# A change to a kernel

A Trainium2 kernel in Tile for eight cores. Each change is traced through the code before it is run; then its result is given, and at the end why.

## The inputs

From the reference program:

~~~python
D_MODEL = 1024
BATCH = 1
SEQ = 256
DEPTH = 2
N_META = 16
CHUNK = 128
PAD = CHUNK
ROPE_THETA = 10000.0
EPS = 1e-6
LB_FLOOR = 1e-30
RET_HEADS = 4
RET_DK = 128
RET_DV = 256
HG_HEADS = 8
HG_DK = 128
HG_DV = 128
DA_HEADS = 8
DA_DH = 64
DA_DV = 2 * DA_DH
N_BRANCH = 3
BRANCH_WIDTH = 1024
D_FF = 2816
CONV_W = 3
Q_BLOCK = 128
MASK_VALUE = -1e30
RET_QK_W = RET_HEADS * RET_DK
RET_V_W = RET_HEADS * RET_DV
HG_K_W = HG_HEADS * HG_DK
HG_V_W = HG_HEADS * HG_DV
DA_QK_W = DA_HEADS * 2 * DA_DH
DA_V_W = DA_HEADS * DA_DV
IN_SPLITS = (RET_QK_W, RET_QK_W, RET_V_W, RET_V_W, HG_K_W, HG_K_W, HG_V_W, HG_V_W, DA_QK_W, DA_QK_W, DA_V_W, N_BRANCH * D_MODEL)
IN_WIDTH = sum(IN_SPLITS)
F32 = jnp.float32
kernel_name = 'hybrid_retention_hgrn2_diffattn_block'
_drawn_inputs = setup_float32
def setup_float32(seed: int = 0) -> dict:
    key = jax.random.key(0)
    ks = jax.random.split(key, 16)
    def nrm(k, shape, scale):
        return jax.random.normal(k, shape, F32) * scale
    return {
        'x': nrm(ks[0], (BATCH, SEQ, D_MODEL), 1.0),
        'meta': nrm(ks[1], (N_META, D_MODEL), 1.0),
        'norm_mix_g': 1.0 + nrm(ks[2], (DEPTH, D_MODEL), 0.02),
        'w_in': nrm(ks[3], (DEPTH, D_MODEL, IN_WIDTH), D_MODEL ** -0.5),
        'w_branch': nrm(ks[4], (DEPTH, N_BRANCH, BRANCH_WIDTH, D_MODEL), BRANCH_WIDTH ** -0.5),
        'w_out': nrm(ks[5], (DEPTH, D_MODEL, D_MODEL), D_MODEL ** -0.5),
        'hg_lb': nrm(ks[6], (DEPTH, HG_K_W), 0.1),
        'da_lambda': nrm(ks[7], (DEPTH, 4, DA_DH), 0.1),
        'da_subln_g': 1.0 + nrm(ks[8], (DEPTH, DA_DV), 0.02),
        'norm_ffn_g': 1.0 + nrm(ks[9], (DEPTH, D_MODEL), 0.02),
        'w_ffn_in': nrm(ks[10], (DEPTH, D_MODEL, 2 * D_FF), D_MODEL ** -0.5),
        'ffn_conv_w': nrm(ks[11], (DEPTH, CONV_W, 2 * D_FF), CONV_W ** -0.5),
        'ffn_conv_b': nrm(ks[12], (DEPTH, 2 * D_FF), 0.01),
        'w_ffn_out': nrm(ks[13], (DEPTH, D_FF, D_MODEL), D_FF ** -0.5),
        'norm_final_g': 1.0 + nrm(ks[14], (D_MODEL,), 0.02),
    }
def setup_float32(seed=0):
    import zlib
    import numpy as np
    out = dict(_drawn_inputs(seed))
    spreads = {}
    factors = {'da_subln_g': 4.753,
     'norm_ffn_g': 2.723,
     'ffn_conv_b': 5.683,
     'norm_final_g': 8.311,
     'hg_lb': 8.0}
    for name, (base, spread) in spreads.items():
        noise = np.random.default_rng([zlib.crc32(name.encode()), seed]).standard_normal(out[name].shape)
        drawn = base * np.exp(spread * noise) if base else spread * noise
        out[name] = __import__('jax').numpy.asarray(drawn.astype(out[name].dtype))
    for name, factor in factors.items():
        out[name] = (out[name] * factor).astype(out[name].dtype)
    return out
def setup_inputs():
    return {k: jnp.asarray(v).astype(jnp.bfloat16) for k, v in setup_float32(0).items()}
~~~

## The kernel

This version passes the check below. Parts that the changes do not touch are left out, as marked.

~~~python
import contextlib
import math
import numpy as np
import concourse.bass as bass
from concourse import mybir
T = 272
T0 = 14
DEPTH = 4
TOL = 150
BIAS = {"hg": 0, "da": 1500, "re": 3000, "rqk": 0}
NM = 16
TILES = [(0, 128), (128, 128), (256, 16)]
LEV = [1, 2, 4, 8, 16, 32, 64, 128, 256]
AX = ("core_a", "core_b", "hbm")
BF = mybir.dt.bfloat16
F32 = mybir.dt.float32
AF = mybir.ActivationFunctionType
OP = mybir.AluOpType
AXL = mybir.AxisListType
def input_shard_spec():
    return {
        "w_branch": (None, None, None, AX),
        "w_out": (None, None, AX),
        "w_ffn_out": (None, None, AX),
        "hg_lb": (None, AX),
    }
def _constants():
# ... lines 28 to 30 left out
    def rope(d):
        inv = 10000.0 ** (-np.arange(0, d, 2, dtype=np.float64) / d)
        ang = inv[:, None] * t[None, :]
        c, s = np.cos(ang), np.sin(ang)
        n = 128 // d
        return (
            np.concatenate([c, c] * n, 0),
            np.concatenate([s, s] * n, 0),
        )
    c1, s1 = rope(128)
    c2, s2 = rope(64)
# ... lines 42 to 50 left out
    hm = np.tile(m, (4, 1, 1)).astype(bf)
# ... lines 52 to 54 left out
        c0 = 0
# ... lines 56 to 64 left out
    def __init__(self, rec, kind, shape, dt, name):
        self.rec, self.kind, self.shape, self.dt, self.name = rec, kind, shape, dt, name
        self.real = None
        self.log = []
        self.uses = 0
        self.slot = None
    def __getitem__(self, idx):
        return View(self, (("idx", idx),), _box(self.shape, idx))
class View:
    def __init__(self, buf, chain, box):
        self.buf, self.chain, self.box = buf, chain, box
    def __getitem__(self, idx):
        return View(self.buf, self.chain + (("idx", idx),), self.box)
    def _m(self, name, *a, **k):
        return View(self.buf, self.chain + ((name, a, k),), self.box)
    def rearrange(self, *a, **k):
        return self._m("rearrange", *a, **k)
    def unsqueeze(self, *a, **k):
        return self._m("unsqueeze", *a, **k)
    def broadcast_to(self, *a, **k):
        return self._m("broadcast_to", *a, **k)
    def real(self):
        x = self.buf.real
        for c in self.chain:
            x = x[c[1]] if c[0] == "idx" else getattr(x, c[0])(*c[1], **c[2])
        return x
# ... lines 91 to 103 left out
def _hit(a, b):
    return all(x[0] < y[1] and y[0] < x[1] for x, y in zip(a, b))
def _res(x):
    return x.real() if isinstance(x, View) else x
class Dyn(View):
    def __init__(self, base, fn):
        super().__init__(base.buf, base.chain, base.box)
        self.fn = fn
    def real(self):
        return self.fn()
def _tile(a, kw):
    up = lambda n: 32 if n <= 32 else 64 if n <= 64 else 128
    k = kw.get("rhs", a[1] if len(a) > 1 else None)
    size = lambda v: v.box[0][1] - v.box[0][0]
    return (up(size(k)), up(size(a[0])))
class Op:
    __slots__ = ("alts", "preds", "succs", "bufs", "prio", "fin", "n", "lat", "bias", "dma", "pre", "pace", "send", "post", "tile")
LAT = {("PE", "S"): 197, ("PE", "V"): 197, ("S", "S"): 143, ("S", "V"): 142, ("V", "V"): 127, ("V", "S"): 128,
       ("S", "G"): 170, ("V", "G"): 155, ("PE", "PE"): 0}
WR = ("out", "accum_out")
class Rec:
    def __init__(self, engines, cap, filler):
        self.eng, self.cap, self.filler = engines, cap, filler
        self.ops, self.group = [], None
        self.slots = {}
    def buf(self, kind, shape, dt, name):
        return Buf(self, kind, list(shape), dt, name)
    def op(self, alts, reads, writes, lat=130, bias=0):
        o = Op()
        o.dma, o.pre, o.pace, o.send, o.tile = 0, 0, False, False, None
        o.alts, o.preds, o.succs, o.bufs, o.n, o.lat, o.bias = alts, set(), [], set(), len(self.ops), lat, bias
# ... lines 135 to 149 left out
        return o
    def dma_op(self, eng, run, reads, writes, cost, bias, issue=420, pre=650, post=1000, paced=False):
        o = self.op([(eng, issue, run)], reads, writes, lat=pre + cost + post, bias=bias)
        o.post = post
        o.dma, o.pre, o.pace = cost, pre, paced
        return o
    def _split(self, a, kw):
        r, w = [], []
        for i, x in enumerate(a):
            (w if i == 0 else r).append(x)
        for k, x in kw.items():
            (w if k in WR else r).append(x)
        return r, w
# ... lines 163 to 175 left out
    def _issue(self, nme, meth, a, kw):
# ... lines 177 to 187 left out
        return getattr(e, meth)(*a2, **k2)
    def begin(self):
        self.group = []
    def end(self):
        g, self.group = self.group, None
        r, w, c = [], [], 0
        for spec, meth, a, kw, cost in g:
            r1, w1 = self._split(a, kw)
            r += r1
            w += w1
            c += cost
        def run():
            for spec, meth, a, kw, cost in g:
                i = self._issue(spec, meth, a, kw)
            return i
        o = self.op([(g[0][0], c, run)], r, w)
        l = [_tile(x[2], x[3]) for x in g]
        o.tile = (l[0], l[-1], sum(x != y for x, y in zip(l, l[1:])))
# ... lines 206 to 218 left out
        slot, uses, fin = {}, {}, {}
        dma, end = 0.0, 0.0
# ... lines 221 to 224 left out
        held, loads, tile = {}, [], [(128, 128)]
        cols = {}
        def rate(t):
            k = int((t + 1774) // 3413)
            if cols.get(k - 1, 0) < 3060:
                return 0.833
            return 0.513 if cols.get(k - 2, 0) >= 3060 else 0.42
        def spend(t, c):
            k = int((t + 1774) // 3413)
            cols[k] = cols.get(k, 0) + c
# ... lines 235 to 339 left out
        for o, e, fn, nf, slots, after in plan:
# ... lines 341 to 350 left out
def kernel(tc, ins, outs):
# ... lines 352 to 361 left out
    with contextlib.ExitStack() as es:
# ... lines 363 to 370 left out
        NPS, NTF, NTB = 7, 12, 13
        fil = pp.tile([128, 512], F32, name="fil")
        fil_src = cp.tile([128, T], BF, name="fil_src")
        def filler(n):
            for _ in range(n):
                nc.tensor.matmul(fil[:, 0:128], lhsT=fil_src[:, 0:128], rhs=fil_src[:, 0:128], start=True, stop=True)
        R = Rec({"PE": nc.tensor, "V": nc.vector, "S": nc.scalar, "G": nc.gpsimd, "SY": nc.sync},
                {"ps": NPS, "tf": NTF, "tb": NTB}, filler)
        def alloc(kind, i):
            if kind == "ps":
                t = pp.tile([128, 512], F32, name=f"ps{i}")
                return {F32: t, BF: t[:].bitcast(BF)}
            return cp.tile([128, T], F32 if kind == "tf" else BF, name=f"{kind}{i}")
        def D(shape, dt, name):
            b = R.buf(None, shape, dt, name)
            b.real = cp.tile(list(shape), dt, name=name)
            return b
        def tf():
            return R.buf("tf", (128, T), F32, "tf")
        def tb():
            return R.buf("tb", (128, T), BF, "tb")
        def ps(dt=F32):
            return R.buf("ps", (128, 512 if dt == F32 else 1024), dt, "ps")
        def tt(out, a, b, op, n=T, fast=False, eng="V"):
            c = (70 + (0.52 if fast else 1.04) * n, 90 + 2.1 * n)
            R(eng, "tensor_tensor", out=out, in0=a, in1=b, op=op, cost=tuple(c[0] if x == "V" else c[1] for x in eng.split("|")))
        def ts(out, a, s1, op0, s2=None, op1=None, n=T, eng="V"):
            ap_ = isinstance(s1, View)
            cv = 70 + 60 * ap_ + (1.04 if a.buf.kind == "ps" else 0.52 if a.buf.dt == F32 else 0.26) * n
            kw = dict(out=out, in0=a, scalar1=s1, scalar2=s2, op0=op0)
            if op1 is not None:
                kw["op1"] = op1
            R(eng, "tensor_scalar", cost=tuple(cv if x == "V" else 120 + 2.7 * n for x in eng.split("|")), **kw)
        def stt(out, a, s, b, op0, op1, n=T):
            R("V", "scalar_tensor_tensor", out=out, in0=a, scalar=s, in1=b, op0=op0, op1=op1, cost=80 + 1.04 * n)
        def act(out, a, f, n=T, **kw):
            c = (52 if a.buf.kind == "ps" else 93) + 0.833 * n + sum(93 if isinstance(v, View) else 0 for v in kw.values())
            R("S", "activation", out, a, f, cost=c, **kw)
        def copy(out, a, n=T, eng="V|S"):
            R(eng, "copy", out=out, in_=a, cost=tuple(70 + 1.04 * n if x == "V" else 52 + 0.833 * n for x in eng.split("|")))
        def mm(out, lhsT, rhs, start, stop, n=T, least=26, **kw):
            R("PE", "matmul", out, lhsT=lhsT, rhs=rhs, start=start, stop=stop, skip_group_check=True,
              cost=0.5 * max(n, least), **kw)
        def tr(out, a, idn, n=128):
            R("PE", "transpose", out, a, idn, cost=0.5 * max(n, 16))
        def memset(x, v, eng="V", n=T):
            R(eng, "memset", x, v, cost=60 + 0.5 * n)
        def dma(out, src, cost=1500, eng="SY", bias=0, paced=False, after=None):
            def run():
                return R.eng[eng].dma_start(out=_res(out), in_=_res(src() if callable(src) else src))
            R.dma_op(eng, run, [src, after], [out], cost, bias, issue=1000 if eng == "G" else 420, paced=paced)
# ... lines 422 to 425 left out
        mats = D((128, 4, 128), BF, "mats")
        sm = D((8, 128), BF, "sm")
        cs = D((128, 4, T), BF, "cs")
        hm = D((128, 6, 32), BF, "hm")
# ... lines 430 to 434 left out
        ident, causal = mats[:, 0, :], mats[:, 3, :]
# ... lines 436 to 450 left out
        def load_pid():
            nonlocal pid
            pid = nc.sync.partition_id()
# ... lines 454 to 459 left out
        def aselect(out, src, op, fill):
            R("G", "affine_select", out=out, in_=src, pattern=[[-1, 128]], compare_op=op, fill=fill, base=0, channel_multiplier=1,
              cost=240)
            R.ops[-1].bias = 60000 if op == OP.is_equal else 30000
# ... lines 464 to 476 left out
        wbuf = {}
        for nm in ("hgf", "hgq", "daq", "dak", "rqk", "hgg", "reg", "mg0", "mg1", "mg2"):
            wbuf[nm] = D((128, 8, 128), BF, f"w_{nm}")
        wbuf["v"] = D((128, 8, 384), BF, "w_v")
        wbuf["f"] = D((128, 2, 8, 352), BF, "w_f")
        W = [dict(wbuf) for _ in range(2)]
# ... lines 483 to 486 left out
        def load_win(l):
            wi = ins["w_in"][l]
            def piece(dst, off):
                for a in ((0, 8),) if l == 0 else ((0, 4), (4, 8)):
                    dma(dst[:, a[0]:a[1]], lambda a=a: wi[128 * a[0]:128 * a[1], bass.ds(off(), 128)].rearrange("(k p) n -> p k n", p=128),
                        182 * (a[1] - a[0]), paced=l == 1)
            base = {"hgf": 4096, "hgq": 3072, "daq": 7168, "dak": 8192, "hgg": 6144, "reg": 2048,
                    "mg0": 10240, "mg1": 11264, "mg2": 12288}
            for nm in ("hgf", "hgq", "daq", "dak"):
                piece(W[l][nm][:], lambda b=base[nm]: pid * 128 + b)
            wv = W[l]["v"]
            piece(wv[:, :, 0:128], lambda: pid * 128 + 5120)
            piece(wv[:, :, 128:256], lambda: pid * 128 + 9216)
            piece(wv[:, :, 256:384], lambda: pid * 128 + 1024)
            piece(W[l]["rqk"][:], lambda: (pid % 2) * 512 + (pid // 2) * 128)
            for nm in ("hgg", "reg", "mg0", "mg1", "mg2"):
                piece(W[l][nm][:], lambda b=base[nm]: pid * 128 + b)
        def load_rest(l):
            for n in (1, 2, 0):
                dma(W[l]["b"][:, n], ins["w_branch"][l, n].rearrange("(p k) n -> p k n", k=8), 800, paced=True)
            dma(W[l]["o"][:, :], ins["w_out"][l].rearrange("(p k) n -> p k n", k=8), 800, paced=True)
            src = ins["w_ffn_out"][l].rearrange("(r c) n -> c r n", c=352)
            for i, n in ((0, 128), (1, 128), (2, 96)):
                for a in ((0, 4), (4, 8)):
                    dma(W[l]["2"][0:n, i, a[0]:a[1]], src[128 * i:128 * i + n, a[0]:a[1]], 182 * (a[1] - a[0]) * n // 128, paced=True)
        def load_wf(l):
            for h in range(2):
                for a in (0, 4):
                    dma(W[l]["f"][:, h, a:a + 4], lambda h=h, a=a: ins["w_ffn_in"][l, 128 * a:128 * a + 512, bass.ds(pid * 352 + 2816 * h, 352)].rearrange(
                        "(k p) n -> p k n", p=128), 1100, paced=True)
        load_win(0)
        dma(cs[:], cs_d[:, :, :], 850)
        dma(hm[:], hm_d[:, :, :], 270)
        dma(lamt[:].rearrange("p l a d -> p (l a d)"), ins["da_lambda"][:, :, :].flatten().rearrange("(p f) -> p f", p=1), 10, "G")
        dma(dec[:], lambda: dec_d[bass.ds(pid // 2, 1)].rearrange("a p q -> (a p) q"), 400)
# ... lines 522 to 524 left out
        for h in range(2):
            dma(cvr[h * 6:h * 6 + 6, 0:352],
                lambda h=h: ins["ffn_conv_w"][:, :, bass.ds(pid * 352 + 2816 * h, 352)].rearrange("l j n -> (l j) n"), 50)
            dma(cvr[12 + h * 2:14 + h * 2, 0:352], lambda h=h: ins["ffn_conv_b"][:, bass.ds(pid * 352 + 2816 * h, 352)], 50)
        load_rest(0)
        load_wf(0)
        ones_f = D((128, T), F32, "ones_f")
        memset(ones_f[:], 1.0)
        epsb = D((128, 1), F32, "epsb")
        memset(epsb[:], 1e-6)
        vt = [D((128, 384), BF, f"vt{j}") for j in range(3)]
        ret_at = D((128, 432), BF, "ret_at")
        wt = D((128, 432), BF, "wt")
        hD = D((128, 3, 128), BF, "hD")
        hO = D((128, 160), BF, "hO")
        q0, q1 = D((128, T), BF, "q0"), D((128, T), BF, "q1")
        q2 = D((128, 48), BF, "q2")
        ub = [D((128, 2 + T), BF, f"u{i}") for i in range(6)]
        for tl in (vt[2], ret_at, wt, hD, q0, q1, q2):
            memset(tl[:], 0.0, "G", 512)
        for u in ub:
            memset(u[:, 0:2], 0.0, "G", 2)
        smT = D((128, 8), F32, "smT")
        p = ps(BF)
        tr(p[:, 0:8], sm[:, :], mats[0:8, 0, 0:8], 8)
        R.ops[-1].bias = 50000
        copy(smT[:], p[:, 0:8], 8)
        D_Hg = D((128, 8, T), BF, "Hg")
        D_r, D_r2, D_rc = D((128, T), F32, "rstd"), D((128, T), F32, "rstd2"), D((128, 2), F32, "rcol")
        F = D((128, 9, T), BF, "F")
        rs = D((128, 2, 2), F32, "rs")
        sk = [F[:, 4 * i:4 * i + 4].rearrange("p a b -> p (a b)") for i in range(3 - 1)] + [F[:, 8]]
        mk = D((128, 16), F32, "mk")
        rq = D((128, 1), F32, "rq")
        R("V", "tensor_reduce", out=mk[:], in_=ident.rearrange("p (t a) -> p t a", a=8), axis=AXL.X, op=OP.add, cost=210)
        for i, xt in enumerate((x0, x1)):
            act(sk[i][:, 0:1024], xt[:], AF.Square, 1024, accum_out=rs[:, i, 0:1])
        act(sk[2][:, 0:128], xq[:], AF.Square, 128, accum_out=rq[:])
        for xt, (o, n) in zip((x0, x1, x2), TILES):
            for hf in range(2):
                p = ps(BF)
                R.begin()
                for k in range(4):
                    kk = 4 * hf + k
                    tr(p[:, 128 * k:128 * k + n], xt[0:n, 128 * kk:128 * kk + 128], mats[0:n, 0, 0:n], n)
                R.end()
                if o == 128 and hf == 1:
                    for k in range(4):
                        act(D_Hg[:, 4 + k, o:o + n], p[:, 128 * k:128 * k + n], AF.Copy, n, scale=smT[:, 4 + k:5 + k])
                    continue
                tt(D_Hg[:, 4 * hf:4 * hf + 4, o:o + n], p[:, 0:512].rearrange("p (k t) -> p k t", k=4)[:, :, 0:n],
                   smT[:, 4 * hf:4 * hf + 4].unsqueeze(2).broadcast_to([128, 4, n]), OP.mult, 4 * n)
        act(rs[:, :, 1], rs[:, :, 0], AF.Ln, 2, scale=1.0 / 1024, bias=epsb[:])
        act(D_rc[:], rs[:, :, 1], AF.Exp, 2, scale=-0.5)
        pr, dr = ps(), tf()
        for j in range(2):
            act(dr[:, 128 * j:128 * j + 128], ident, AF.Copy, 128, scale=D_rc[:, j:j + 1])
        R.begin()
        for j in range(2):
            mm(pr[:, 128 * j:128 * j + 128], ones_f[:, 0:128], dr[:, 128 * j:128 * j + 128], True, True, 512)
        R.end()
        copy(D_r[:, 0:256], pr[:, 0:256], 256)
        pr2, dr2 = ps(), tf()
        ts(dr2[:, 0:16], mk[:], rq[:], OP.mult, n=16)
        mm(pr2[:, 0:16], ones_f[:, 0:128], dr2[:, 0:16], True, True, 100)
        act(dr2[:, 16:32], pr2[:, 0:16], AF.Ln, 16, scale=1.0 / 1024, bias=epsb[:])
        act(D_r[:, 256:272], dr2[:, 16:32], AF.Exp, 16, scale=-0.5)
        p = ps(BF)
        R.begin()
        for xt, (o, n) in zip((x0, x1, x2), TILES):
            tr(p[:, o:o + n], Dyn(xt[0:n, :], lambda xt=xt, n=n: xt.real[0:n, :].rearrange("p (k d) -> p k d", k=8)[:, bass.ds(po_reg, 1), :].rearrange(
                "p a d -> p (a d)")), mats[0:n, 0, 0:n], n)
        R.end()
        copy(hown[:], p[:, 0:T])
        smT2 = D((128, 16), F32, "smT2")
        p = ps(BF)
        tr(p[:, 0:16], sm2[:, :], mats[0:16, 0, 0:16])
        copy(smT2[:], p[:, 0:16], 16)
        cz, sel2 = D((48, 16), F32, "cz"), D((48, 16), F32, "sel2")
        memset(cz[:], 0.0, "V", 16)
        memset(sel2[:], 0.0, "V", 16)
        for a in (0, 32):
            copy(cz[a:a + 16, :], mats[a:a + 16, 3, a:a + 16], 16, "V")
            copy(sel2[a:a + 16, :], mats[a:a + 16, 0, a:a + 16], 16, "V")
        lbc = D((128, 2, 3), F32, "lbc")
        for i, v in enumerate((1e-30, 1.0, -1.0)):
            memset(lbc[:, 0, i:i + 1], v, "V", 1)
        lt = D((128, 4), F32, "lt")
        tt(lt[:, 0:1], smT2[:, 1:2], smT2[:, 0:1], OP.subtract, 1)
        ts(lt[:, 0:1], lt[:, 0:1], -43.0, OP.max, n=1)
        act(lt[:, 1:2], lt[:, 0:1], AF.Exp, 1, scale=-1.0)
        ts(lt[:, 1:2], lt[:, 1:2], 1.0, OP.add, n=1)
        R("V", "reciprocal", out=lt[:, 2:3], in_=lt[:, 1:2], cost=70)
        ts(lbc[:, 1, 0:1], lt[:, 2:3], 1e-30, OP.max, n=1)
        ts(lbc[:, 1, 1:2], lt[:, 2:3], -1.0, OP.mult, 1.0, OP.add, n=1)
        ts(lbc[:, 1, 2:3], lt[:, 2:3], 1.0, OP.mult, -1.0, OP.add, n=1)
        lami = [0.8 - 0.6 * math.exp(-0.3 * l) for l in range(2)]
        lp = D((1, 2, 2, 64), F32, "lp")
        tt(lp[:], lamt[:, :, 0:4:2, :], lamt[:, :, 1:4:2, :], OP.mult, 256)
        ls, nl1 = D((1, 4), F32, "ls"), D((1, 2), F32, "nl1")
        R("V", "tensor_reduce", out=ls[:], in_=lp[:].rearrange("p a b c -> p (a b) c"), axis=AXL.X, op=OP.add, cost=340)
        act(ls[:], ls[:], AF.Exp, 4)
        nlam, sub = D((128, 2), F32, "nlam"), D((128, 2), F32, "sub")
        for l in range(2):
            stt(nl1[:, l:l + 1], ls[:, 2 * l + 1:2 * l + 2], -lami[l], ls[:, 2 * l:2 * l + 1], OP.add, OP.subtract, 1)
            ts(sub[:, l:l + 1], smT2[:, 2 + l:3 + l], 1.0 - lami[l], OP.mult, n=1)
        p = ps()
        mm(p[:, 0:2], ones_f[0:1, 0:128], nl1[:], True, True, 100)
        copy(nlam[:], p[:, 0:2], 2, "V")
        cvT = D((128, 3, 16), F32, "cvT")
        p = ps(BF)
        R.begin()
        for i in range(3):
            tr(p[:, 16 * i:16 * i + 16], cvr[:, 128 * i:128 * i + 128], mats[0:16, 0, 0:16], 16)
        R.end()
        copy(cvT[:].rearrange("p a b -> p (a b)"), p[:, 0:48], 48)
        dg = [D((128, 6, 3, 128), BF, f"dg{l}") for l in range(2)]
        def build_diag(l):
            for h in range(2):
                for i in range(3):
                    for j in range(3):
                        c = h * 6 + l * 3 + j
                        ts(dg[l][:, h * 3 + i, j, :], ident, cvT[:, i, c:c + 1], OP.mult, n=128, eng="V|G")
        coll = es.enter_context(tc.collective(replica_groups=groups, shared_outs=shared, sems=26))
        sem_it = iter(coll.sems)
        def bcast(dst, src, pat="R p f -> S p R f", cost=1547, bias=0, crit=True, **sizes):
            def run():
                sem = next(sem_it)
                inc = coll.remote_dma_broadcast_einops(_res(dst), _res(src), remote_sem=sem, repeat=pat,
                                                       sizes=sizes or None)
                coll.wait_inc(sem, inc, acquire=[_res(dst)])
            R.dma_op("G", run, [src], [dst], cost, bias, issue=60, pre=300, post=200).send = crit
        PERM = "R (a b) f -> S (R a) b f"
        def send_row(src, dst, c0=0):
            q_, pss = tb(), ps()
            tn = T - c0
            act(q_[:, c0:], src[:, c0:T], AF.Square, tn)
            mm(pss[0:1, c0:T], ones_bf[:, 0:1], q_[:, c0:], True, True, tn)
            row = rows[row_it[0] % 2]
            row_it[0] += 1
            copy(row[:, c0:], pss[0:1, c0:T], tn)
            bcast(dst[:, c0:], row[:, c0:], "R p f -> S (R p) f", 60, crit=dst is not Gs)
        def gather_ln(G_, lhs, width, c0=0):
            pr, ln = ps(), tf()
            mm(pr[:, c0:T], lhs, G_[:, c0:], True, True, T - c0)
            act(ln[:, c0:], pr[:, c0:T], AF.Ln, T - c0, scale=1.0 / width, bias=epsb[:])
            return ln
        def rcol(r):
            pc = ps()
            R.begin()
            for j, (o, n) in enumerate(TILES[:2]):
                mm(pc[0:n, j:j + 1], r[0:1, o:o + n], ones_f[0:1, 0:1], True, True, 100)
            R.end()
            copy(D_rc[:, 0:2], pc[:, 0:2], 2)
            return D_rc
        def proj(w, H, c0=0):
            p = ps()
            for hf in range(2):
                R.begin()
                for k in range(4 * hf, 4 * hf + 4):
                    mm(p[:, c0:T], w[:, k, :], H[:, k, c0:], k == 0, k == 7, T - c0)
                R.end()
            return p
        def nlsig(x, c0=0):
            e, L = tf(), tf()
            act(e[:, c0:], x[:, c0:T], AF.Exp, T - c0, scale=-1.0)
            act(L[:, c0:], e[:, c0:], AF.Ln, T - c0, bias=1.0)
            return L
        kf, hq = D((128, T), BF, "kf"), D((128, T), BF, "hq")
        csr = D((128, 4, T), BF, "csr")
        kd = D((128, T), BF, "kd")
        D_sq = F
        pm_, pc_ = D((128, 2, 6, 32), F32, "pm_"), D((128, 2, 32), F32, "pc_")
        pm2 = D((16, 5, 16), F32, "pm2")
        o_hg, o_da, o_re = (D((128, T), BF, f"o{i}") for i in range(3))
        P = [D((128, 2, 256), BF, f"P{j}") for j in range(2)]
        dgm = [D((128, 2, 128), BF, f"dgm{j}") for j in range(2)]
        sml = [[D((128, 2), F32, f"sml{j}{i}") for i in range(3)] for j in range(2)]
        s2, P2, dg2 = D((48, T), F32, "s2"), D((48, T), BF, "P2"), D((48, 16), BF, "dg2")
        nm2, sl2, ri2 = (D((48, 1), F32, f"s2{i}") for i in range(3))
        qkx = D((128, T), BF, "qkx")
        rows = [D((1, T), BF, f"row{i}") for i in range(2)]
        row_it = [0]
        sgb = [D((128, T), BF, f"mg{n}_s") for n in range(3)]
        yb, h1b, h1, h2b, h2 = D((128, T), BF, "yb"), D((128, T), BF, "h1b"), D((128, T), F32, "h1"), D((128, T), BF, "h2b"), D((128, T), F32, "h2")
        ab = [D((128, T), BF, f"a{i}") for i in range(3)]
        hg_ = D((128, T), F32, "hg_")
        hft = D((128, 2, 130), BF, "hft")
        hlo = D((128, T), BF, "hlo")
        wcol = [0, 272, 416]
        for l in range(2):
            w = W[l]
            c0 = T0 * l
            tn = T - c0
            xs = int(1547 * tn / T)
            if l == 0:
                Hg, r, rc = D_Hg, D_r, D_rc
            else:
                Hg, r = Gh, D_r
                act(r[:], gather_ln(Gq2, ones_bf[0:8, :], 1024)[:], AF.Exp, scale=-0.5)
                rc = rcol(r)
            p = proj(w["hgf"], Hg)
            fl = tf()
            tt(fl[:], p[:, :T], r[:], OP.mult)
            ts(fl[:], fl[:], -43.0, OP.max)
            L = nlsig(fl[:])
            sig, lf, cb = tf(), tf(), tf()
            act(sig[:], L[:], AF.Exp, scale=-1.0)
            act(lf[:], sig[:], AF.Ln, scale=lbc[:, l, 1:2], bias=lbc[:, l, 0:1])
            ts(kf[:], sig[:], lbc[:, l, 2:3], OP.mult, lbc[:, l, 1:2], OP.add)
            R("V", "tensor_tensor_scan", out=cb[:], data0=ones_f[:], data1=lf[:], initial=0.0, op0=OP.mult, op1=OP.add, cost=620)
            p = proj(w["hgq"], Hg)
            tt(hq[:], p[:, :T], r[:], OP.mult)
            for i in (2, 3, 0, 1):
                tt(csr[:, i], cs[:, i], r[:], OP.mult, eng="V|G")
            def roped(wname, pm, ti, outs_):
                p = proj(w[wname], Hg)
                qb = tb()
                copy(qb[:], p[:, :T])
                p2 = ps()
                mm(p2[:, :T], mats[:, pm, :], qb[:], True, True)
                t1, t2 = tb(), tb()
                tt(t1[:], qb[:], csr[:, ti], OP.mult, fast=True, eng="V|G")
                tt(t2[:], p2[:, :T], csr[:, ti + 1], OP.mult)
                for dst, lo, hi, a, b in outs_:
                    tt(dst, t1[lo:hi, a:b], t2[lo:hi, a:b], OP.add, n=b - a, fast=True)
            roped("daq", 2, 2, [(q0[0:64, :], 0, 64, 0, T), (q1[64:128, :], 64, 128, 0, T),
                                (q2[0:64, 0:16], 0, 64, 256, T), (q2[64:128, 32:48], 64, 128, 256, T)])
            roped("dak", 2, 2, [(kd[:], 0, 128, 0, T)])
            for j, (o, n) in enumerate(TILES[:2]):
                p = ps()
                for hf in range(4):
                    R.begin()
                    for k in range(2 * hf, 2 * hf + 2):
                        mm(p[0:n, 0:384], Hg[:, k, o:o + n], w["v"][:, k, :], k == 0, k == 7, 384)
                    R.end()
                act(vt[j][0:n, :], p[0:n, 0:384], AF.Copy, 384, scale=rc[0:n, j:j + 1])
            p = ps()
            R.begin()
            for c in range(3):
                for k in range(8):
                    mm(p[:, 16 * c:16 * c + 16], w["v"][:, k, 128 * c:128 * c + 128], Hg[:, k, 256:272], k == 0, k == 7, 16, least=50)
            R.end()
            v2 = tb()
            tt(v2[:, 0:48].rearrange("p (c t) -> p c t", c=3), p[:, 0:48].rearrange("p (c t) -> p c t", c=3),
               r[:, 256:272].unsqueeze(1).broadcast_to([128, 3, 16]), OP.mult, 48)
            p = ps(BF)
            R.begin()
            for c in range(3):
                tr(p[0:16, 128 * c:128 * c + 128], v2[:, 16 * c:16 * c + 16], ident)
            R.end()
            copy(vt[2][0:16, :], p[0:16, 0:384], 384)
            for li, m in enumerate(LEV):
                Dm, E = tf(), tb()
                if m <= 64:
                    nb = T // (2 * m)
                    full = nb * 2 * m
                    def sp(x):
                        return x.rearrange("p (b h m) -> p b h m", h=2, m=m)
                    cv, dv = sp(cb[:, 0:full]), sp(Dm[:, 0:full])
                    mid = cv[:, :, 0, m - 1:m].broadcast_to([128, nb, m])
                    tt(dv[:, :, 1, :], cv[:, :, 1, :], mid, OP.subtract, full // 2, eng="V|G")
                    tt(dv[:, :, 0, :], mid, cv[:, :, 0, :], OP.subtract, full // 2, eng="V|G")
                else:
                    full = min(2 * m, T)
                    ts(Dm[:, m:full], cb[:, m:full], cb[:, m - 1:m], OP.subtract, n=full - m)
                    ts(Dm[:, 0:m], cb[:, 0:m], cb[:, m - 1:m], OP.subtract, -1.0, OP.mult, n=m)
                act(E[:, 0:full], Dm[:, 0:full], AF.Exp, full)
                if m <= 64:
                    ev, fv, kv, qv = sp(E[:, 0:full]), sp(F[:, li, 0:full]), sp(kf[:, 0:full]), sp(hq[:, 0:full])
                    tt(fv[:, :, 0, :], ev[:, :, 0, :], kv[:, :, 0, :], OP.mult, full // 2, m > 1, "V|G")
                    tt(fv[:, :, 1, :], ev[:, :, 1, :], qv[:, :, 1, :], OP.mult, full // 2, m > 1, "V|G")
                else:
                    tt(F[:, li, 0:m], E[:, 0:m], kf[:, 0:m], OP.mult, m, True, "V|G")
                    tt(F[:, li, m:full], E[:, m:full], hq[:, m:full], OP.mult, full - m, True, "V|G")
            pd = ps()
            for v in range(6):
                def pick(a, b):
                    return (kf[:, a:b], hq[:, a:b]) if v == 0 else (F[:, v - 1, a:b], F[:, v - 1, a:b])
                R.begin()
                for j in range(2):
                    for g in range(4):
                        o = 128 * j + 32 * g
                        lt_, rt_ = pick(o, o + 32)
                        c = (j * 6 + v) * 32
                        mm(pd[32 * g:32 * g + 32, c:c + 32], lt_, rt_, True, True, 12, least=12, tile_position=(0, 32 * g))
                if v < 5:
                    lt_, rt_ = pick(256, 272)
                    mm(pd[0:16, 384 + 16 * v:400 + 16 * v], lt_, rt_, True, True, 12, least=12)
                R.end()
            tt(pm_[:], pd[:, 0:384].rearrange("p (j v q) -> p j v q", j=2, v=6),
               hm[:].unsqueeze(1).broadcast_to([128, 2, 6, 32]), OP.mult, 384)
            R("V", "tensor_reduce", out=pc_[:], in_=pm_[:].rearrange("p j v q -> p j q v"), axis=AXL.X, op=OP.add, cost=470)
            for g in range(4):
                copy(hD[32 * g:32 * g + 32, 0:2, 32 * g:32 * g + 32], pc_[32 * g:32 * g + 32], 64)
            tt(pm2[:], pd[0:16, 384:464].rearrange("p (v q) -> p v q", v=5), hm[0:16, 0:5, 0:16], OP.mult, 80)
            R("V", "tensor_reduce", out=hD[0:16, 2, 0:16], in_=pm2[:].rearrange("p v q -> p q v"), axis=AXL.X, op=OP.add, cost=150)
            po = ps()
            R.begin()
            for a in (0, 64, 128, 192):
                b = a % 128
                mm(po[b:b + 32, a + 32:a + 64], F[:, 5, a:a + 32], F[:, 5, a + 32:a + 64], True, True, 32, tile_position=(0, b))
            R.end()
            R.begin()
            for o in (0, 128):
                mm(po[0:64, o + 64:o + 128], F[:, 6, o:o + 64], F[:, 6, o + 64:o + 128], True, True, 64)
            R.end()
            R.begin()
            mm(po[:, 256:384], F[:, 7, 0:128], F[:, 7, 128:256], True, True, 128)
            mm(po[:, 384:400], F[:, 8, 0:128], F[:, 8, 256:272], True, True, 16)
            mm(po[:, 400:416], F[:, 8, 128:256], F[:, 8, 256:272], True, True, 16)
            R.end()
            pov = po[:, 0:256].rearrange("p (j q) -> p j q", j=2)
            copy(hD[0:64, 0:2, 64:128], pov[0:64, :, 64:128], 128)
            copy(hD[0:32, 0:2, 32:64], pov[0:32, :, 32:64], 64)
            copy(hD[64:96, 0:2, 96:128], pov[64:96, :, 96:128], 64)
            copy(hO[:], po[:, 256:416], 160)
            oh = ps()
            R.begin()
            for j, (o, n) in enumerate(TILES):
                mm(oh[:, o:o + n], vt[j][:, 0:128], hD[:, j, 0:n], j == 0, False, n)
            mm(oh[:, 128:272], vt[0][:, 0:128], hO[:, 0:144], False, False, 144)
            mm(oh[:, 256:272], vt[1][:, 0:128], hO[:, 144:160], False, True, 16)
            R.end()
            def sumsq(srcs):
                pss = ps()
                for i, s_ in enumerate(srcs):
                    q_ = tb()
                    act(q_[:], s_, AF.Square)
                    mm(pss[:, :T], ones_bf[:], q_[:], i == 0, i == len(srcs) - 1)
                ln = tf()
                act(ln[:], pss[:, :T], AF.Ln, scale=1.0 / (128 * len(srcs)), bias=epsb[:])
                return ln
            def gate(wname):
                p = proj(w[wname], Hg, c0)
                g_, gc = tb(), tb()
                tt(g_[:, c0:], p[:, c0:T], r[:, c0:], OP.mult, tn)
                ts(gc[:, c0:], g_[:, c0:], -43.0, OP.max, n=tn)
                return g_, nlsig(gc[:], c0)
            def gated(src, ln, gl, dst):
                ln, src, dst = (v[:, c0:T] for v in (ln, src, dst))
                g_, L = gl
                s_ = tb()
                L2 = tf()
                stt(L2[:, c0:T], ln, 0.5, L[:, c0:T], OP.mult, OP.add, tn)
                act(s_[:, c0:T], L2[:, c0:T], AF.Exp, tn, scale=-1.0)
                s3 = tb()
                tt(s3[:, c0:T], s_[:, c0:T], g_[:, c0:T], OP.mult, tn, fast=True)
                tt(dst, src, s3[:, c0:T], OP.mult, tn)
            ghg = gate("hgg")
            lnh = sumsq([oh[:, :T]])
            gated(oh, lnh, ghg, o_hg)
            bcast(Go[1][:, :, c0:], o_hg[:, c0:], PERM, cost=xs, crit=False, bias=BIAS["hg"], b=8)
            pw = ps()
            for j, (o, n) in enumerate(TILES):
                kn = o + n
                p = ps()
                if j < 2:
                    R.begin()
                    for m, qz in enumerate((q0, q1)):
                        mm(p[:, 256 * m:256 * m + kn], qz[:, o:o + n], kd[:, 0:kn], m == 0, False, kn)
                        mm(p[:, 256 * m + o:256 * m + kn], ident, causal, False, m == 1, 128)
                    R.end()
                    sv = p[:].rearrange("p (m k) -> p m k", m=2)[:, :, 0:kn]
                    nmx, sl, ri = sml[j]
                    R("V", "tensor_reduce", out=nmx[:], in_=sv, axis=AXL.X, op=OP.max, negate=True, cost=80 + 2.08 * kn)
                    ts(nmx[:], nmx[:], 0.125, OP.mult, n=2)
                    for m in range(2):
                        act(P[j][:, m, 0:kn], sv[:, m, :], AF.Exp, kn, bias=nmx[:, m:m + 1], scale=0.125, accum_out=sl[:, m:m + 1])
                    R("V", "reciprocal", out=ri[:], in_=sl[:], cost=80)
                    tt(ri[:, 1:2], ri[:, 1:2], nlam[:, l:l + 1], OP.mult, 1)
                    for m in range(2):
                        ts(dgm[j][:, m], ident, ri[:, m:m + 1], OP.mult, n=128)
                    R.begin()
                    for kb in range(j + 1):
                        c = wcol[kb] + o - TILES[kb][0]
                        for m in range(2):
                            mm(pw[:, c:c + 128], P[j][:, m, 128 * kb:128 * kb + 128], dgm[j][:, m], m == 0, m == 1, 128)
                    R.end()
                else:
                    mm(p[0:48, 0:T], q2[:], kd[:], True, True)
                    copy(s2[:, 0:256], p[0:48, 0:256], 256)
                    tt(s2[:, 256:272], p[0:48, 256:272], cz[:], OP.add, 16)
                    R("V", "tensor_reduce", out=nm2[:], in_=s2[:], axis=AXL.X, op=OP.max, negate=True, cost=350)
                    ts(nm2[:], nm2[:], 0.125, OP.mult, n=1)
                    act(P2[:], s2[:], AF.Exp, bias=nm2[:], scale=0.125, accum_out=sl2[:])
                    R("V", "reciprocal", out=ri2[:], in_=sl2[:], cost=80)
                    tt(ri2[32:48], ri2[32:48], nlam[32:48, l:l + 1], OP.mult, 1)
                    ts(dg2[:], sel2[:], ri2[:], OP.mult, n=16)
                    R.begin()
                    for kb, (ko, kn_) in enumerate(TILES):
                        c = wcol[kb] + o - ko
                        mm(pw[0:kn_, c:c + 16], P2[:, ko:ko + kn_], dg2[:], True, True, 16)
                    R.end()
            copy(wt[:, 0:272], pw[:, 0:272])
            copy(wt[:, 272:416], pw[:, 272:416], 144)
            copy(wt[0:16, 416:432], pw[0:16, 416:432], 16)
            def av(vcol, A):
                po_ = ps()
                R.begin()
                for j, (o, n) in enumerate(TILES):
                    mm(po_[:, o:T], vt[j][:, vcol:vcol + 128], A[:, wcol[j]:wcol[j] + T - o], j == 0, j == 2, T - o)
                R.end()
                return po_
            od = av(128, wt)
            lnd = sumsq([od[:, :T]])
            sd = tf()
            act(sd[:], lnd[:], AF.Exp, scale=-0.5)
            stt(o_da[:], od[:, :T], sub[:, l:l + 1], sd[:], OP.mult, OP.mult)
            bcast(Go[2][:, :, c0:], o_da[:, c0:], PERM, cost=xs, crit=False, bias=BIAS["da"], b=8)
            roped("rqk", 1, 0, [(qkx[:], 0, 128, 0, T)])
            bcast(Gr[:], qkx[:], crit=False, bias=BIAS["rqk"])
            psr = ps()
            R.begin()
            for j, (o, n) in enumerate(TILES):
                mm(psr[0:n, wcol[j]:wcol[j] + T - o], Dyn(Gr[:], lambda o=o, n=n: Gr.real[:, bass.ds(pk, 1), o:o + n].rearrange("p a t -> p (a t)")),
                   Dyn(Gr[:], lambda o=o: Gr.real[:, bass.ds(pq, 1), o:T].rearrange("p a t -> p (a t)")), True, True, T - o)
            R.end()
            tt(ret_at[:, 0:416], psr[:, 0:416], dec[:, 0:416], OP.mult, 416)
            tt(ret_at[0:16, 416:432], psr[0:16, 416:432], dec[0:16, 416:432], OP.mult, 16)
            or0 = av(256, ret_at)
            send_row(or0, Gs)
            lnr_ = gather_ln(Gs, sel[:], 256)
            grg = gate("reg")
            gated(or0, lnr_, grg, o_re)
            bcast(Go[0][:, :, c0:], o_re[:, c0:], PERM, cost=xs, crit=False, bias=BIAS["re"], b=8)
            for n in range(3):
                _, L = gate(f"mg{n}")
                act(sgb[n][:, c0:], L[:, c0:], AF.Exp, tn, scale=-1.0)
            if l == 0:
                load_win(1)
                load_rest(1)
            ys = []
            for n in (0, 2, 1):
                p = ps()
                R.begin()
                for k in range(8):
                    mm(p[:, c0:T], w["b"][:, n, k, :], Go[n][:, k, c0:], k == 0, k == 7, tn)
                R.end()
                y_ = tf()
                tt(y_[:, c0:], p[:, c0:T], sgb[n][:, c0:], OP.mult, tn)
                ys.append(y_)
            y2 = tf()
            tt(y2[:, c0:], ys[0][:, c0:], ys[1][:, c0:], OP.add, tn, eng="V|G")
            tt(yb[:, c0:], y2[:, c0:], ys[2][:, c0:], OP.add, tn)
            bcast(Gy[:, :, c0:], yb[:, c0:], PERM, cost=xs, b=8)
            p = ps()
            for hf in range(2):
                R.begin()
                for k in range(4 * hf, 4 * hf + 4):
                    mm(p[:, c0:T], w["o"][:, k, :], Gy[:, k, c0:], k == 0, k == 7, tn)
                R.end()
            hprev = hown if l == 0 else h2
            ts(hg_[:], hprev[:], smT2[:, 4 + l:5 + l], OP.mult)
            stt(h1b[:, c0:], p[:, c0:T], smT2[:, 4 + l:5 + l], hg_[:, c0:], OP.mult, OP.add, tn)
            bcast(Gh1[:, :, c0:], h1b[:, c0:], cost=xs)
            tt(h1[:, c0:], p[:, c0:T], hprev[:, c0:], OP.add, tn)
            send_row(h1, Gq1, c0)
            if l == 0:
                build_diag(0)
                build_diag(1)
            Hf, rf = Gh1, D_r2
            act(rf[:, c0:], gather_ln(Gq1, ones_bf[0:8, :], 1024, c0)[:, c0:], AF.Exp, tn, scale=-0.5)
            for i, n in ((0, 128), (1, 128), (2, 96)):
                cps = []
                for h in range(2):
                    p = ps()
                    for hf in range(2):
                        R.begin()
                        for k in range(4 * hf, 4 * hf + 4):
                            mm(p[0:n, c0:T], w["f"][:, h, k, 128 * i:128 * i + n], Hf[:, k, c0:], k == 0, k == 7, tn)
                        R.end()
                    u = ub[h * 3 + i]
                    tt(u[0:n, 2 + c0:2 + T], p[0:n, c0:T], rf[0:n, c0:], OP.mult, tn)
                    pc = ps()
                    c1 = c0 + 2 * l
                    R.begin()
                    for j in range(3):
                        mm(pc[0:n, c1:T], dg[l][0:n, h * 3 + i, j, 0:n], u[0:n, c1 + j:T + j], j == 0, j == 2, T - c1)
# ... lines 1004 to 1053 left out
                R("V", "tensor_reduce", out=ss[:, :, 0:1], in_=Gf[:, :, :, 128:129].rearrange("p r j c -> p j c r"), axis=AXL.X,
                  op=OP.add, cost=90)
# ... lines 1056 to 1067 left out
        def pace(inst, after):
            tc.add_manual_dep(inst.ins, after.ins.name,
                              mybir.DependencyInfo(mybir.DependencyClass.Sync, mybir.DependencyReason.DATA), reason="pace")
        plan, end, sends = R.plan()
# ... lines 1072 to 1080 left out
~~~

## The check

Each version is built for the chip and then run in the instruction-level simulator with its race detector on. The run must end, and the outputs must be finite and agree with the reference within bounds. A version can fail by a data race, a semaphore race, a deadlock, NaN or inf, wrong values, a read of memory that it has not written, or a refusal by the build. The simulator fills memory that was never written with NaN and refuses most reads of bytes that still belong to an earlier tile. Tile gives a tile its slot at its first write; tiles of one tag take their slots in the order in which the code first writes them, while other ready work may be reordered; a deadlock over slots is found when the kernel is built. The race detector takes semaphore waits and drains, with what follows from them, as order. Queue order serves between TensorE's matmuls and transposes, except in the row-tile case below; on another engine it does not order a compute instruction's write after an earlier compute instruction's read, whatever the distance. It also counts as data races, when nothing orders them, two engines on one PSUM bank and 32-partition quadrant, reads included; two matmuls from different row tiles of one tiling mode into one bank and quadrant; and two Pool instructions in which different Q7 cores both read or both write the same 16 partitions, the cores being counted from each operand's start partition. A wait on an engine's compute instruction covers its earlier compute instructions. Most reads of SBUF or PSUM bytes last written under another tensor's name are refused, padding included.

## Change 1, to the kernel above

~~~diff
--- before.py
+++ after.py
@@ -537,7 +537,7 @@
         wt = D((128, 432), BF, "wt")
         hD = D((128, 3, 128), BF, "hD")
         hO = D((128, 160), BF, "hO")
-        q0, q1 = D((128, T), BF, "q0"), D((128, T), BF, "q1")
+        qd, q0, q1 = (D((128, T), BF, f"q{i}") for i in range(3))
         q2 = D((128, 48), BF, "q2")
         ub = [D((128, 2 + T), BF, f"u{i}") for i in range(6)]
         for tl in (vt[2], ret_at, wt, hD, q0, q1, q2):
@@ -600,11 +600,11 @@
         p = ps(BF)
         tr(p[:, 0:16], sm2[:, :], mats[0:16, 0, 0:16])
         copy(smT2[:], p[:, 0:16], 16)
-        cz, sel2 = D((48, 16), F32, "cz"), D((48, 16), F32, "sel2")
-        memset(cz[:], 0.0, "V", 16)
+        cz, sel2 = D((128, 48), BF, "cz"), D((48, 16), F32, "sel2")
+        memset(cz[:], 0.0, "V", 48)
         memset(sel2[:], 0.0, "V", 16)
         for a in (0, 32):
-            copy(cz[a:a + 16, :], mats[a:a + 16, 3, a:a + 16], 16, "V")
+            copy(cz[0:16, a:a + 16], mats[0:16, 0, 0:16], 16, "V")
             copy(sel2[a:a + 16, :], mats[a:a + 16, 0, a:a + 16], 16, "V")
         lbc = D((128, 2, 3), F32, "lbc")
         for i, v in enumerate((1e-30, 1.0, -1.0)):
@@ -691,16 +691,16 @@
             act(L[:, c0:], e[:, c0:], AF.Ln, T - c0, bias=1.0)
             return L
         kf, hq = D((128, T), BF, "kf"), D((128, T), BF, "hq")
-        csr = D((128, 4, T), BF, "csr")
         kd = D((128, T), BF, "kd")
         D_sq = F
-        pm_, pc_ = D((128, 2, 6, 32), F32, "pm_"), D((128, 2, 32), F32, "pc_")
-        pm2 = D((16, 5, 16), F32, "pm2")
+        pm_ = D((128, 2, 6, 32), BF, "pm_")
+        pm2 = D((128, 5, 16), BF, "pm2")
+        memset(pm2[:], 0.0, "G", 80)
         o_hg, o_da, o_re = (D((128, T), BF, f"o{i}") for i in range(3))
         P = [D((128, 2, 256), BF, f"P{j}") for j in range(2)]
         dgm = [D((128, 2, 128), BF, f"dgm{j}") for j in range(2)]
         sml = [[D((128, 2), F32, f"sml{j}{i}") for i in range(3)] for j in range(2)]
-        s2, P2, dg2 = D((48, T), F32, "s2"), D((48, T), BF, "P2"), D((48, 16), BF, "dg2")
+        P2, dg2 = D((48, T), BF, "P2"), D((48, 16), BF, "dg2")
         nm2, sl2, ri2 = (D((48, 1), F32, f"s2{i}") for i in range(3))
         qkx = D((128, T), BF, "qkx")
         rows = [D((1, T), BF, f"row{i}") for i in range(2)]
@@ -735,22 +735,21 @@
             R("V", "tensor_tensor_scan", out=cb[:], data0=ones_f[:], data1=lf[:], initial=0.0, op0=OP.mult, op1=OP.add, cost=620)
             p = proj(w["hgq"], Hg)
             tt(hq[:], p[:, :T], r[:], OP.mult)
-            for i in (2, 3, 0, 1):
-                tt(csr[:, i], cs[:, i], r[:], OP.mult, eng="V|G")
-            def roped(wname, pm, ti, outs_):
+            def roped(wname, pm, ti, dst):
                 p = proj(w[wname], Hg)
                 qb = tb()
                 copy(qb[:], p[:, :T])
+                t1, t2 = tb(), tb()
+                tt(t1[:], qb[:], cs[:, ti], OP.mult, fast=True, eng="V|G")
+                tt(t2[:], qb[:], cs[:, ti + 1], OP.mult, fast=True, eng="V|G")
                 p2 = ps()
-                mm(p2[:, :T], mats[:, pm, :], qb[:], True, True)
-                t1, t2 = tb(), tb()
-                tt(t1[:], qb[:], csr[:, ti], OP.mult, fast=True, eng="V|G")
-                tt(t2[:], p2[:, :T], csr[:, ti + 1], OP.mult)
-                for dst, lo, hi, a, b in outs_:
-                    tt(dst, t1[lo:hi, a:b], t2[lo:hi, a:b], OP.add, n=b - a, fast=True)
-            roped("daq", 2, 2, [(q0[0:64, :], 0, 64, 0, T), (q1[64:128, :], 64, 128, 0, T),
-                                (q2[0:64, 0:16], 0, 64, 256, T), (q2[64:128, 32:48], 64, 128, 256, T)])
-            roped("dak", 2, 2, [(kd[:], 0, 128, 0, T)])
+                mm(p2[:, :T], ident, t1[:], True, False)
+                mm(p2[:, :T], mats[:, pm, :], t2[:], False, True)
+                tt(dst, p2[:, :T], r[:], OP.mult)
+            roped("daq", 2, 2, qd[:])
+            for dst, lo, o, n in ((q0[0:64, :], 0, 0, T), (q1[64:128, :], 64, 0, T), (q2[0:64, 0:16], 0, 256, 16), (q2[64:128, 32:48], 64, 256, 16)):
+                R("V|S|G", "copy", out=dst, in_=qd[lo:lo + 64, o:o + n], cost=(70 + 0.26 * n, 93 + 0.833 * n, 120 + 2.1 * n))
+            roped("dak", 2, 2, kd[:])
             for j, (o, n) in enumerate(TILES[:2]):
                 p = ps()
                 for hf in range(4):
@@ -814,11 +813,18 @@
                 R.end()
             tt(pm_[:], pd[:, 0:384].rearrange("p (j v q) -> p j v q", j=2, v=6),
                hm[:].unsqueeze(1).broadcast_to([128, 2, 6, 32]), OP.mult, 384)
-            R("V", "tensor_reduce", out=pc_[:], in_=pm_[:].rearrange("p j v q -> p j q v"), axis=AXL.X, op=OP.add, cost=470)
+            tt(pm2[0:16], pd[0:16, 384:464].rearrange("p (v q) -> p v q", v=5), hm[0:16, 0:5, 0:16], OP.mult, 80)
+            pz = ps()
+            R.begin()
+            for v in range(6):
+                mm(pz[:, 0:64].rearrange("p (j q) -> p j q", j=2), ident, pm_[:, :, v, :], v == 0, v == 5, 64)
+            for v in range(5):
+                mm(pz[:, 64:80], ident, pm2[:, v, :], v == 0, v == 4, 16)
+            R.end()
+            pzv = pz[:, 0:64].rearrange("p (j q) -> p j q", j=2)
             for g in range(4):
-                copy(hD[32 * g:32 * g + 32, 0:2, 32 * g:32 * g + 32], pc_[32 * g:32 * g + 32], 64)
-            tt(pm2[:], pd[0:16, 384:464].rearrange("p (v q) -> p v q", v=5), hm[0:16, 0:5, 0:16], OP.mult, 80)
-            R("V", "tensor_reduce", out=hD[0:16, 2, 0:16], in_=pm2[:].rearrange("p v q -> p q v"), axis=AXL.X, op=OP.add, cost=150)
+                copy(hD[32 * g:32 * g + 32, 0:2, 32 * g:32 * g + 32], pzv[32 * g:32 * g + 32], 64)
+            copy(hD[0:16, 2, 0:16], pz[0:16, 64:80], 16)
             po = ps()
             R.begin()
             for a in (0, 64, 128, 192):
@@ -859,7 +865,7 @@
                 p = proj(w[wname], Hg, c0)
                 g_, gc = tb(), tb()
                 tt(g_[:, c0:], p[:, c0:T], r[:, c0:], OP.mult, tn)
-                ts(gc[:, c0:], g_[:, c0:], -43.0, OP.max, n=tn)
+                ts(gc[:, c0:], g_[:, c0:], -43.0, OP.max, n=tn, eng="V|G")
                 return g_, nlsig(gc[:], c0)
             def gated(src, ln, gl, dst):
                 ln, src, dst = (v[:, c0:T] for v in (ln, src, dst))
@@ -902,12 +908,14 @@
                             mm(pw[:, c:c + 128], P[j][:, m, 128 * kb:128 * kb + 128], dgm[j][:, m], m == 0, m == 1, 128)
                     R.end()
                 else:
-                    mm(p[0:48, 0:T], q2[:], kd[:], True, True)
-                    copy(s2[:, 0:256], p[0:48, 0:256], 256)
-                    tt(s2[:, 256:272], p[0:48, 256:272], cz[:], OP.add, 16)
-                    R("V", "tensor_reduce", out=nm2[:], in_=s2[:], axis=AXL.X, op=OP.max, negate=True, cost=350)
+                    R.begin()
+                    mm(p[0:48, 0:T], q2[:], kd[:], True, False)
+                    mm(p[0:48, 256:272], cz[:], causal[:, 0:16], False, True, 16)
+                    R.end()
+                    s2 = p[0:48, 0:T]
+                    R("V", "tensor_reduce", out=nm2[:], in_=s2, axis=AXL.X, op=OP.max, negate=True, cost=360)
                     ts(nm2[:], nm2[:], 0.125, OP.mult, n=1)
-                    act(P2[:], s2[:], AF.Exp, bias=nm2[:], scale=0.125, accum_out=sl2[:])
+                    act(P2[:], s2, AF.Exp, bias=nm2[:], scale=0.125, accum_out=sl2[:])
                     R("V", "reciprocal", out=ri2[:], in_=sl2[:], cost=80)
                     tt(ri2[32:48], ri2[32:48], nlam[32:48, l:l + 1], OP.mult, 1)
                     ts(dg2[:], sel2[:], ri2[:], OP.mult, n=16)
@@ -932,7 +940,7 @@
             act(sd[:], lnd[:], AF.Exp, scale=-0.5)
             stt(o_da[:], od[:, :T], sub[:, l:l + 1], sd[:], OP.mult, OP.mult)
             bcast(Go[2][:, :, c0:], o_da[:, c0:], PERM, cost=xs, crit=False, bias=BIAS["da"], b=8)
-            roped("rqk", 1, 0, [(qkx[:], 0, 128, 0, T)])
+            roped("rqk", 1, 0, qkx[:])
             bcast(Gr[:], qkx[:], crit=False, bias=BIAS["rqk"])
             psr = ps()
             R.begin()
~~~

### Trace

1. Hunks in order.
   - Line 537: `qd, q0, q1` come from one generator with `f"q{i}"`; `q2` keeps its own line.
   - `cz` becomes (128, 48) bf16, with identity blocks at columns 0 and 32.
   - `csr`, `pc_` and `s2` go. `pm_` and `pm2` become bf16, and `pm2` gains 128 rows and a memset.
   - `roped` multiplies by `cs` first, accumulates two matmuls in `p2`, then multiplies by `r`. `qd` is copied into `q0`, `q1`, `q2`.
   - The reduces over `pm_`, `pm2` become matmuls into a new `ps` buffer `pz`.
   - `gc` may run on G.
   - The 48-row score tile gets its mask by matmul and is read from PSUM.

2. Names in the first hunk. Before, `q0`, `q1`, `q2` were the names of three tiles. The generator now runs i = 0, 1, 2: `qd` gets "q0", `q0` gets "q1", `q1` gets "q2". The next line is `q2 = D((128, 48), BF, "q2")`. So a (128, 272) tile and a (128, 48) tile, 544 and 96 bytes a partition, are both made by `b.real = cp.tile(list(shape), dt, name=name)` under "q2".

3. Does a repeated name matter? Tile tags a tile by its name unless a tag or an offset is given, and tiles of one tag share the pool's slots. `D` passes no tag and no offset. Every `D` call goes through the same variable, so the differing `name` is what keeps persistent tiles apart. Other similar names remain distinct: `P0`, `P1` from the list against "P2"; "s20" to "s22" for `nm2`, `sl2`, `ri2`; "sml00" to "sml12". Only "q2" repeats. The pool line for `cp` is left out, so its `bufs` is not printed. A pool in which everything is persistent and each slot tile is named apart (`f"{kind}{i}"`) fits one slot per name.

4. The lifetimes under one slot. First writes are the memsets in `for tl in (vt[2], ret_at, wt, hD, q0, q1, q2)`. `q1` is written first and takes the slot; `q2`'s memset then needs the slot back, which requires every access to `q1` to be done.
   - Layer 0: `q1[64:128]` is written from `qd` and read by `mm(p[:, 256 * m:256 * m + kn], qz[:, o:o + n], ...)` for j = 0 and 1.
   - Layer 0, j = 2: `mm(p[0:48, 0:T], q2[:], kd[:], True, False)` reads `q2`.
   - Layer 1: `q1` is written and read again.

5. Can `q1`'s last access happen before `q2`'s first write? The layer 0 read of `q2` feeds `P2`, then `pw`, `wt`, `od`, `o_da`, `Go[2]`, `y2`/`yb`, `Gy`, `h1`, and through the feed-forward part the layer 1 input `Gh`. `qd` of layer 1 comes from `Gh`, and `q1` of layer 1 from `qd`. So `q1`'s last access depends on `q2`'s memset, which waits for that last access. This is a cycle. With the memsets swapped by the planner (lines left out), the same holds the other way: `q1` would wait for `q2`'s layer 1 read, which needs layer 0's `q1`. No order escapes.

6. Rope algebra. Is rotating after the sine product the same? `np.concatenate([s, s] * n, 0)` gives both halves of a pair equal sine rows, so the permutation commutes with the product. `r` depends on the column only, so applying it last is equal. The two matmuls run `True, False` then `False, True` over the same 272 columns: the first clears the bits, the second adds. This closes.

7. `pm2` contraction. `ident` contracts 128 rows, while only rows 0 to 15 are written by `tt(pm2[0:16], ...)`. Would unwritten NaN times zero spread? `memset(pm2[:], 0.0, "G", 80)` fills all 128 rows first, and `pm_` is written whole from `pd`, so the new reads meet written bytes.

8. `pz` groups. `pz[:, 64:80]` with `v == 0` clears the bank's written bits after columns 0:64 have finished. The Trainium skill's PSUM page says that bits and not data are cleared, and nothing adds to columns 0:64 later. Both groups are full-array matmuls, so no row tiles differ. The copies read 32-partition blocks and `pz[0:16, 64:80]`, all written.

9. Mask matmul. `cz` is zero except rows 0 to 15, where columns 0:16 and 32:48 hold identity. The product with `causal[:, 0:16]` gives the 16 by 16 causal block in rows 0:16 and 32:48, zero in 16:32. The old `mats[a:a + 16, 3, a:a + 16]` is the same diagonal block. The first matmul covers 0:272 with start, the second adds on 256:272. VectorE and ScalarE may both read PSUM; `s2` is a View of `p`, so the dependence is recorded. Closed.

10. Engine choices. The `qd` copies keep partitions 0:64 or 64:128 on both sides, all in SBUF, so G may take them. On G, `q1[64:128]` starts at partition 64, while the memset of `q1` starts at 0, so different Q7 cores could write the same partitions. Whether these copies run on G depends on the plan and `_issue`, both left out. This stays open, but only as a run-time possibility. The mapping of `"copy"` to G is also in `_issue`. `gc` on G reads the SBUF tile `g_`, which is legal there.

11. Weighing. The arithmetic hunks hold on the printed lines. The fault of step 5 is met while the build assigns slots, before anything runs, and on every order of the two first writes; the Pool question in step 10 is only possible and later. The remaining doubt is the pool's hidden `bufs` and how a repeated name is treated. Forecast: the tiles `q1` and `q2`, both named "q2", wait on each other for one slot, and the build reports a deadlock.

Verdict before the run: it deadlocks (chance of passing: 6 in 100).

### Result

The version deadlocked.

~~~text
concourse.bass_interp.DeadlockException: Deadlock detected!
Tile q2_165 (needed by I-349, InstMemset from kernel.py::188) is waiting for a slot of tag 'q2' (without tag= or offset=, a tile's tag is its name) of pool 'const' (bufs=1); all of that tag's slots are held by q2_164.
If the tiles on a line above must be live at the same time, raise bufs= for their tag or give some of them another tag.
Core 0, ins I-356, InstDMACopy from kernel.py::420 deadlocked waiting for instruction I-349, InstMemset from kernel.py::188 to start in instruction I-356
Core 0, ins I-377, InstDMACopy from kernel.py::420 deadlocked waiting for instruction I-356, InstDMACopy from kernel.py::420 to start in instruction I-377
Core 0, ins I-393, InstMemset from kernel.py::188 deadlocked waiting for instruction I-377, InstDMACopy from kernel.py::420 to start in instruction I-393
Core 0, ins I-402, InstMemset from kernel.py::188 deadlocked waiting for instruction I-393, InstMemset from kernel.py::188 to start in instruction I-402
Core 0, ins I-404, InstMemset from kernel.py::188 deadlocked waiting for instruction I-402, InstMemset from kernel.py::188 to start in instruction I-404
Core 0, ins I-416, InstMemset from kernel.py::188 deadlocked waiting for instruction I-414, InstMemset from kernel.py::
~~~

## Trying a fix

Steps 2 to 5 found this fault. The held tile q2_164 is the (128, 272) tile called `q1`, third of the generator; q2_165, needed by memset I-349, is the (128, 48) `q2`. Pool 'const' has bufs=1, so the tiles need separate names.

~~~diff
--- before.py
+++ after.py
@@ -538,5 +538,5 @@
         hD = D((128, 3, 128), BF, "hD")
         hO = D((128, 160), BF, "hO")
-        qd, q0, q1 = (D((128, T), BF, f"q{i}") for i in range(3))
+        qd, q0, q1 = (D((128, T), BF, nm) for nm in ("qd", "q0", "q1"))
         q2 = D((128, 48), BF, "q2")
         ub = [D((128, 2 + T), BF, f"u{i}") for i in range(6)]
~~~

With "qd", "q0", "q1" and "q2" each tile has its own slot, and the cycle is gone. Space should fit: `csr`, `pc_` and `s2` free 3520 bytes a partition, `pm_` and `pm2` shrink, while `qd` adds 544 and `cz` 32. The remaining risk is step 10: a Pool copy into `q1[64:128]` or `q2[64:128, 32:48]` counts its cores from partition 64, its Pool memset from 0. An order through other engines is likely, so passing is favoured. Chance of passing: 77 in 100.

The patched version passed the check.

The run confirms that separate names close the deadlock. That q2_164 is `q1` is read from the order of the `D` calls and of the memsets; the message does not print it, and the planner's lines are left out. The patch cures the fault for the check, adds no order and gives up nothing of the change. The hunks of change 1 passed together; none was tested alone. Whether the `qd` copies went to Pool is not printed, and the patched version was not run on a chip.

## Why change 1 failed

The deciding rule is in the message: a tile made without `tag=` or `offset=` has its name as its tag, and tiles of one tag share the pool's slots, here a single one. `D` passes only `name=name`.

Before the change the two lines gave `q0`, `q1` and `q2` the names "q0", "q1" and "q2", one each; the change gave `q1` the name "q2" too. The distinct names alone protected the tiles, and the patched line restores that.

On a chip. The build stops while the instructions are being ordered, so no program exists and nothing reaches a chip.

The trace in hindsight. The forecast before the run was right: step 2 found the repeated name and step 5 the cycle.

False, and harmless: step 1's "`pm2` gains 128 rows"; it goes from 16 rows to 128, a gain of 112.

The result settles the doubt in steps 3 and 11 about the pool's `bufs` and the treatment of a repeated name. Step 5 rested in part on left-out lines, those that write `Gh`. Step 3's "Only "q2" repeats" covers printed names only.

Step 10's Pool question, copies starting at partition 64 against the memset starting at 0, could arise only if the left-out plan put those copies on Pool. The patched version has the same lines and passed the check; whether those copies went to Pool there is not printed.

To carry over. When a change adds a persistent tile to a generator that builds names from an index, write out every generated name and compare it with the explicit names beside it: where their tag has bufs=1, two tiles of one name, made without `tag=` or `offset=`, that must be live together deadlock.
